# A change to a kernel

A Trainium2 kernel in raw Bass. Each change is traced through the code before it is run; then its result is given, and at the end why.

## The inputs

From the reference program:

~~~python
D_MODEL = 1024
BATCH = 1
SEQ = 512
DEPTH = 2
CHUNK = 64
Q_BLOCK = 128
RMS_EPS = 1e-6
ROPE_THETA = 500000.0
MLA_ROPE_THETA = 10000.0
MACARON_WEIGHT = 0.5
N_MOD = 9
D_FF = 2816
FOX_HEADS = 8
FOX_HD = 64
FOX_GATE_BIAS = 3.0
DSA_HEADS = 8
DSA_HD = 64
DSA_ROT = DSA_HD // 4
IDX_HEADS = 4
IDX_HD = 64
IDX_ROT = IDX_HD // 4
DSA_TOPK_MAX = 256
MLA_HEADS = 8
MLA_NOPE = 128
MLA_ROPE = 64
MLA_V = 128
MLA_Q_LORA = 384
MLA_KV_LORA = 256
MLA_DOWN = MLA_Q_LORA + MLA_KV_LORA + MLA_ROPE
HYB_SIZES = (FOX_HEADS * FOX_HD, FOX_HEADS * FOX_HD, FOX_HEADS * FOX_HD, FOX_HEADS,
             DSA_HEADS * DSA_HD, DSA_HEADS * DSA_HD, DSA_HEADS * DSA_HD,
             IDX_HEADS * IDX_HD, IDX_HEADS, IDX_HD)
HYB_IN = sum(HYB_SIZES)
HYB_OUT = FOX_HEADS * FOX_HD + DSA_HEADS * DSA_HD
N_EVEN = (DEPTH + 1) // 2
N_ODD = DEPTH // 2
D_FF_2 = 4 * D_MODEL
EPS = 1e-6
NEG_BIG = -1e30
M_HEADS = 4
M_DIM = D_MODEL // 16
M_WIDTH = M_HEADS * M_DIM
M_CONV = 4
M_CHUNK = 128
def setup_inputs(seed=0):
    out = dict(first_inputs(seed))
    for name, value in second_inputs(seed + 1).items():
        if name != "x":
            out[name + "_2"] = value
    return out
def setup_inputs(seed=0):
    import zlib
    import numpy as np
    out = dict(_drawn_inputs(seed))
    spreads = {}
    factors = {'norm_g': 5.083,
     'fox_b_f': 3.504,
     'mla_q_norm': 8.0,
     'mla_kv_norm': 8.0,
     'mlstm_norm_g_2': 8.0,
     'diff_q_norm_g_2': 7.515,
     'diff_k_norm_g_2': 7.57,
     'diff_subln_g_2': 4.37,
     'hgrn_lb_param_2': 3.283,
     'hgrn_norm_g_2': 8.0}
    for name, (base, spread) in spreads.items():
        noise = np.random.default_rng([zlib.crc32(name.encode()), seed]).standard_normal(out[name].shape)
        drawn = base * np.exp(spread * noise) if base else spread * noise
        out[name] = __import__('jax').numpy.asarray(drawn.astype(out[name].dtype))
    for name, factor in factors.items():
        out[name] = (out[name] * factor).astype(out[name].dtype)
    return out
~~~

## The kernel

This version passes the check below. Parts that the changes do not touch are left out, as marked.

~~~python
import math
from contextlib import ExitStack
import numpy as np
import concourse.bass as bass
from concourse import mybir
F32 = mybir.dt.float32
F32R = mybir.dt.float32r
I32 = mybir.dt.int32
U32 = mybir.dt.uint32
ALU = mybir.AluOpType
ACT = mybir.ActivationFunctionType
AX = mybir.AxisListType
P = 128
T = 512
NB = T // P
# ... lines 16 to 23 left out
TOPK = 128
NEG = -1e30
LOWEST = -3e38
RMS_EPS = 1e-6
FOX_H = 8
DSA_H = 8
# ... lines 30 to 54 left out
def slab_loop(eng, n, body, chains=(), unroll=RING, peel=None):
# ... lines 56 to 60 left out
    if turns >= 2:
        for ch, per in chains:
# ... lines 63 to 68 left out
        for ch, _ in chains:
# ... lines 70 to 76 left out
        self.it, self.per, self.base = None, 0, 0
    def enter(self, per):
        self.base, self.per = self.n, per
# ... lines 80 to 86 left out
        self.eng.wait_ge(self.sem, self.n if self.it is None else self.it * self.per + self.n)
class Place:
    def __init__(self, eng, sems):
        self.eng, self.sems = eng, sems
        self.slab = self.group = self.ada = 0
# ... lines 92 to 98 stand in the diff
        self.eng.wait_ge(self.sems(name), self.seen[name])
    def passed(self, name, n=1):
        self.seen[name] = self.seen.get(name, 0) + n
    def groups_taken(self):
        if self.group:
# ... lines 104 to 112 left out
FQ, FK, DQ, DK, IQ, IK, GT, FV, DV, DMASK = 0, 4, 8, 12, 16, 18, 19, 20, 24, 28
CQ, CKV, KR, QN, QR, KN, MV = 0, 3, 5, 6, 14, 18, 26
XQ, XK, XO, AQ, AK, HQ, HF, HG, GI, GF, XV, AV, HV, SP = 0, 2, 4, 6, 10, 14, 16, 18, 20, 21, 22, 24, 28, 30
def build(nc, x, small, consts, consts2, pos, adab, w, out):
    with ExitStack() as ctx:
        sems = {}
        def s(name):
            if name not in sems:
                sems[name] = ctx.enter_context(nc.semaphore(name))
            return sems[name]
# ... lines 123 to 128 left out
        def over(name, shape, base, chunk=0):
# ... lines 130 to 132 left out
        big = sb("big", [P, 32, T])
        wk = sb("wk", [P, 6, T])
        tabs = sb("tabs", [P, 4, T])
        ring = sb("ring", [P, RING, SLAB])
        S = sb("S", [P, 2, T])
        E = sb("E", [P, 4, T])
        ET = sb("ET", [P, 2, T])
# ... lines 140 to 148 left out
        rt = sb("rt", [P, T])
        rstd = sb("rstd", [P, T])
        sq = sb("sq", [P, 2, T])
        st = sb("st", [P, 64])
        stat = sb("stat", [P, 4, 4])
# ... lines 154 to 159 left out
        w_hi = over("w_hi", [P, 2, SLAB], "S")
# ... lines 161 to 165 left out
        LP = [ctx.enter_context(nc.psum_tensor(f"LP{i}", [P, 2, T], F32)) for i in range(2)]
        XB = [ctx.enter_context(nc.psum_tensor(f"XB{i}", [P, T], F32)) for i in range(4)]
        LPF = [t[:, :, :].rearrange("p a b -> p (a b)") for t in LP]
        rts, rstds = [rt[:, :], cst2[:, NCONST2:NCONST2 + T]], [rstd[:, :], cst2[:, NCONST2 + T:NCONST2 + 2 * T]]
        def cc(name, a=0, n=None):
            t, (o, wd) = (cst, COFF[name]) if name in COFF else (cst2, COFF2[name])
# ... lines 172 to 177 stand in the diff
            return sm[:, SOFF[name][0] + a:SOFF[name][0] + a + n]
        def blk(b):
            return slice(b * P, (b + 1) * P)
        def half(i):
            return slice(64 * (i % 2), 64 * (i % 2) + 64)
# ... lines 183 to 185 left out
        fv, dv = vals(FV, T), vals(DV, T)
        mv = [vals(MV + 2 * i, 256) for i in range(3)] + [tmpf[:, 0:1024].rearrange("p (t c) -> p t c", c=256)]
        xv, av, hv = vals(XV, 256), vals(AV, T), vals(HV, 256)
        def ffn_order(up, down, ada, more=0):
            return [(up + "a", FC // 2, DC * 256, ada, 1), (down + "a", DC, FC // 2 * P, more, 1),
                    (up + "b", FC // 2, DC * 256, ada, 1), (down + "b", DC, FC // 2 * P, 0, 1)]
        ORDER = ffn_order("gu00", "dn00", FC // 2, 2)
        ORDER += [("hyb", 10, DC * 256, 0, 1), ("hybv", 4, DC * 256, 0, 1), ("hybo", 4, DC * 256, 0, 0)]
# ... lines 194 to 197 left out
        for l in range(DEPTH):
            ORDER += [(f"in{l}", 11, DC * 256, 0, 1), (f"inv{l}", 4, DC * 256, 0, 1), (f"wo{l}", 4, DC * 256, 0, 0)]
            for part in "ab":
                ORDER += [(f"up{l}{part}", 8, DC * 256, 0, 1), (f"down{l}{part}", DC, 16 * P, 0, 1)]
        WIDTH = {name: (n, width, ada) for name, n, width, ada, _ in ORDER}
        CUT = {name for name, _, _, _, two in ORDER if two}
        CUT_SLABS, slabs = [], 0
        for name, n, width, _, two in ORDER:
            CUT_SLABS += [(slabs + k, width) for k in range(n if two else 0)]
            slabs += n
        def beside(pl, name):
            n, _, ada = WIDTH[name]
            return min(ada, N_ADA - (UP0 + 1) - pl.ada) if ada else 0
# ... lines 211 to 222 left out
        def _(sp):
# ... lines 224 to 232 left out
            def load_first(slab):
                name, _, width, _, _ = ORDER[0]
# ... lines 235 to 276 left out
        def _(pe):
            pl = Place(pe, s)
            def mm(o, lhsT, rhs, start=True, stop=True):
                return pe.matmul(o, lhsT=lhsT, rhs=rhs, start=start, stop=stop)
# ... lines 281 to 285 left out
            def linear(name, kind, src, after=None):
                n, width, _ = WIDTH[name]
# ... lines 288 to 332 left out
            def square_sum(n, weights):
                if pl.norm:
                    pe.wait_ge(s("rt_ready"), pl.norm)
                for c in range(n):
                    pe.wait_ge(s("sq_ready"), pl.sq + c + 1)
# ... lines 338 to 341 left out
            def square_sums(n, weights):
                for i in range(n) if isinstance(n, int) else n:
                    pe.wait_ge(s("rt_ready"), pl.norm - (i > 0))
                    pe.wait_ge(s("sq_ready"), pl.sq + 1)
                    mm(XB[i % 2][:, :], weights, sq[:, i % 2, :]).then_inc(s("sq_used"), 1)
                    pl.sq += 1
                    pl.norm += 1
            def total_sum():
# ... lines 350 to 354 left out
                mm(XB[0][:, :], cc("ones"), sq[:, (DC - 1) % 2, :], start=False).then_inc(s("total_ready"), 1)
# ... lines 356 to 386 left out
            def rotate(chunks, weights, ready=None):
                for i, c in enumerate(chunks):
                    if ready:
                        pl.got(ready)
                    if pl.rope + i >= 2:
                        pe.wait_ge(s("rope_done"), pl.rope + i - 1)
                    mm(XB[1 + (pl.rope + i) % 2][:, :], weights, big[:, c, :]).then_inc(s("rot_done"), 1)
                pl.rope += len(chunks)
            def attention(heads, score, val, hd, maps=1):
                per = P // hd
                n_units = heads * NB
                pl.groups_taken()
                if pl.rope:
                    pe.wait_ge(s("rope_done"), pl.rope)
                u0, p0, h0 = pl.unit, pl.prob, pl.head
                for n in range(n_units + 3):
                    if n < n_units:
                        hh, qb = divmod(n, NB)
                        for m in range(maps):
                            k = u0 + n * maps + m
                            if k >= 2:
                                pe.wait_ge(s("smax_done"), k - 1)
                            score(hh, m, qb, XB[k % 2]).then_inc(s("scores_done"), 1)
                    if 0 <= n - 2 < n_units:
                        i, qb = n - 2, (n - 2) % NB
                        k = p0 + i
                        if k >= 2:
                            pe.wait_ge(s("pt_done"), k - 1)
                        pe.wait_ge(s("probs_done"), k + 1)
                        src = wk[:, 4 + k % 2, :] if maps == 2 else E[:, k % 4, :]
                        for b in range(qb + 1):
                            last = pe.transpose(XB[2 + k % 2][:, blk(b)], src[:, blk(b)], cc("ident"))
                        last.then_inc(s("transposed"), 1)
                    if n >= 3:
                        i = n - 3
                        hh, qb = divmod(i, NB)
                        k, g = p0 + i, h0 + hh // per
                        if i % (per * NB) == 0 and g >= 2:
                            pe.wait_ge(s("o_taken"), g - 1)
                        pe.wait_ge(s("pt_done"), k + 1)
                        o = LP[0][half(hh) if per == 2 else slice(0, P), g % 2, blk(qb)]
                        for b in range(qb + 1):
                            last = mm(o, val(hh, b), ET[:, k % 2, blk(b)], start=b == 0, stop=b == qb)
                        last.then_inc(s("pv_done"), 1)
                pl.unit += n_units * maps
                pl.prob += n_units
                pl.head += heads // per
            pe.wait_ge(s("cond_ready"), 1)
            for a in range(UP0):
                o = XB[3][:, 2 * a:2 * a + 2]
                if a % 2 == 0:
                    wa = first_ada(pe, a)
                    for f in range(2):
                        for c in range(DC):
                            last = mm(o[:, f:f + 1], wa[:, c * 256 + f * P:c * 256 + f * P + P],
                                      csil[:, c:c + 1], start=c == 0, stop=c == DC - 1)
                else:
# ... lines 444 to 446 left out
                    for f in range(2):
                        last = mm(o[:, f:f + 1], ada_acc[:, f * P:(f + 1) * P], cc("ones", 0, 1))
# ... lines 449 to 452 left out
            ffn("gu00", "dn00")
            src = norm(u_hi1)
            linear("hyb", "fm", src)
            linear("hybv", "tm", src)
            rotate(list(range(DQ, DQ + 8)) + [IQ, IQ + 1, IK], cc("rot16"))
# ... lines 458 to 470 stand in the diff
                qb, i = n // IDX_H + 1, n % IDX_H
                if n >= 2:
                    pe.wait_ge(s("idx_relu"), n - 1)
                mm(XB[n % 2][:, 0:(qb + 1) * P], big[half(i), IQ + i // 2, blk(qb)],
# ... lines 475 to 486 stand in the diff
            ffn("gu10", "dn10")
            linear("mlad", "fm", norm(u_hi1))
            square_sum(3, cc("ones"))
            square_sum(2, cc("ones"))
            pl.got("latent_ready", 2)
# ... lines 492 to 494 left out
            rotate([KR] + list(range(QR, QR + 4)), cc("rot64"))
            def mla_score(hh, _, qb, bank):
                W = (qb + 1) * P
                mm(bank[:, 0:W], big[:, QN + hh, blk(qb)], big[:, KN + hh, 0:W], stop=False)
                return mm(bank[:, 0:W], big[half(hh), QR + hh // 2, blk(qb)], big[half(hh), KR, 0:W],
                          start=False)
            attention(MLA_H, mla_score, lambda hh, b: mv[hh // 2][:, b, blk(hh % 2)], P)
            pe.wait_ge(s("o_taken"), pl.head)
# ... lines 503 to 506 left out
            for l in range(DEPTH):
                src = norm(u_hi2)
                linear(f"in{l}", "fm", src)
                linear(f"inv{l}", "tm", src,
                       after=lambda k: square_sums(range(2 * k, 2 * k + 2), cc("blk64")))
# ... lines 512 to 533 left out
                for n in range(4 * NB + 1):
                    hh, b = divmod(n, NB)
                    if n < 4 * NB:
                        if b == 0:
                            if l * 4 + hh:
                                pe.wait_ge(s("g_taken"), l * 4 + hh)
                            mm(XB[0][:, :], cc("ident")[0:4, hh:hh + 1].to_broadcast([4, P]),
                               gate_row(slice(0, 4), 5)).then_inc(s("g_ready"), 1)
                        if u0 + n >= 2:
                            pe.wait_ge(s("ms_ready"), u0 + n - 1)
                        mm(XB[1 + n % 2][:, 0:T - b * P], big[half(hh), XK + hh // 2, blk(b)],
                           big[half(hh), XQ + hh // 2, b * P:T]).then_inc(s("mqk_done"), 1)
# ... lines 546 to 548 left out
                for cp in range(2):
                    if cp:
                        pl.got("em_taken")
                    mm(XB[3][:, :], cc("sel4", cp * P, P)[0:4, :], gate_row(slice(0, 4), 1)).then_inc(s("em_ready"), 1)
                    square_sum(1, cc("blk64"))
                pl.got("em_taken")
                for cp in range(2):
                    for step in range(10):
                        pl.got("z_ready")
                        for j in range(2):
# ... lines 559 to 562 left out
                            bank, z = XB[k % 4], E[r, step % 2, :]
# ... lines 564 to 595 left out
        def _(act):
            pl = Place(act, s)
            def f(o, i, fn, **kw):
                return act.activation(o, i, fn, **kw)
            def rms(srcs, size):
                for c, src in enumerate(srcs):
                    if pl.sq + c >= 2:
                        act.wait_ge(s("sq_used"), pl.sq + c - 1)
                    f(sq[:, c % 2, :], src, ACT.Square).then_inc(s("sq_ready"), 1)
                pl.sq += len(srcs)
                act.wait_ge(s("sq_used"), pl.sq)
                if pl.norm:
                    act.wait_ge(s("rstd_ready"), pl.norm)
                f(rt[:, :], XB[0][:, :], ACT.Sqrt, scale=1.0 / size, bias=cc("eps")).then_inc(s("rt_ready"), 1)
                pl.norm += 1
            def square_one(i, src):
                if pl.sq >= 2:
                    act.wait_ge(s("sq_used"), pl.sq - 1)
                f(sq[:, i % 2, :], src, ACT.Square).then_inc(s("sq_ready"), 1)
# ... lines 615 to 628 left out
            def high(q, it=0):
# ... lines 630 to 634 left out
                f(w_hi[:, q % 2, 0:width], ring[:, slot, 0:width], ACT.Copy).then_inc(s("w_high"), 1)
# ... lines 636 to 650 left out
            def high_input(dst, shift=None):
                for c in range(DC + 1):
# ... lines 653 to 657 left out
                    if c:
                        if shift is not None:
                            pl.got("u_shifted")
                        f(dst[:, c - 1, :], u[:, c - 1, :], ACT.Copy).then_inc(s("u_high"), 1)
                pl.tu += DC
            def hrms(per=1, cut_at=(7,), normed=False):
                if pl.norm:
                    act.wait_ge(s("total_ready"), pl.seen.get("total_ready", 0))
                for c in range(DC):
# ... lines 667 to 675 left out
                    f(sq[:, c % 2, :] if c else sqa, h[:, c, :], ACT.Square).then_inc(s("h_squared"), 1)
# ... lines 677 to 680 left out
                f(rt[:, :], XB[0][:, :], ACT.Sqrt, scale=1.0 / D, bias=cc("eps")).then_inc(s("rt_ready"), 1)
# ... lines 682 to 686 left out
            def ffn(l, j, up, down, per=1):
# ... lines 688 to 692 left out
                for part in "ab":
                    g0, s0 = pl.group, pl.slab
                    def silu(k, it):
                        act.wait_ge(s("lin_done"), at(s0 + k + 1, it, RING))
                        p = (g0 + k) % 2
                        f(tmp[:, p, 0:T], LP[p][:, 0, :], ACT.Silu).then_inc(s("silu_done"), 1)
# ... lines 699 to 702 left out
                    if up + part == "gu11a":
                        pl.got("lb_shifted")
                        f(st[:, 22:26], st[:, 18:22], ACT.Exp).then_inc(s("lb_exp"), 1)
                        pl.got("lam_dots")
                        f(st[:, 46:50], st[:, 42:46], ACT.Exp).then_inc(s("lam_exp"), 1)
# ... lines 708 to 710 left out
            def angles(first):
                for i in range(first, first + 2):
                    pl.got("ang_ready")
                    f(tabs[:, i, :], big[:, 26 + i % 2, :], ACT.Sin).then_inc(s("tab_ready"), 1)
            def attention(heads, scale, hd, maps=1):
                n_units = heads * NB
                u0, p0 = pl.unit, pl.prob
                for n in range(n_units + 2):
                    if n < n_units:
                        W = (n % NB + 1) * P
                        for m in range(maps):
                            k = u0 + n * maps + m
                            act.wait_ge(s("smax_done"), k + 1)
                            if maps == 2:
                                if p0 + n >= 2:
                                    act.wait_ge(s("probs_done"), p0 + n - 1)
                            elif p0 + n >= 4:
                                act.wait_ge(s("transposed"), p0 + n - 3)
                            e = (2 * (p0 + n) + m) % 4 if maps == 2 else (p0 + n) % 4
                            f(E[:, e, 0:W], S[:, k % 2, 0:W], ACT.Exp, scale=scale, bias=stat[:, k % 4, 0:1],
                              accum_out=stat[:, k % 4, 1:2]).then_inc(s("exp_done"), 1)
                    if n >= 2:
                        k = p0 + n - 2
                        W = ((n - 2) % NB + 1) * P
                        act.wait_ge(s("transposed"), k + 1)
                        if k >= 2:
                            act.wait_ge(s("pv_done"), k - 1)
# ... lines 738 to 743 stand in the diff
            act.wait_ge(s("x_in"), 16)
            ffn(0, 0, "gu00", "dn00")
            hrms()
            high_input(u_hi1, (3 * 1) * DC)
            high(pl.cut + 1)
            layer("hyb")
            layer("hybv", last=True)
            def log_sigmoid_parts(row):
                pl.got("gate_abs")
                r = slice(0, row)
                f(gate_row(r, 2), gate_row(r, 2), ACT.Exp, scale=-1.0).then_inc(s("scalar_chain"), 1)
                pl.got("scalar_chain")
                f(gate_row(r, 2), gate_row(r, 2), ACT.Ln, bias=1.0).then_inc(s("gate_ln"), 1)
            log_sigmoid_parts(8)
            for n in range(3 * IDX_H):
                act.wait_ge(s("idx_done"), n + 1)
                if n >= 2:
# ... lines 761 to 768 stand in the diff
            hrms()
            high_input(u_hi1, (N_MOD + 3 * 1) * DC)
            high(pl.cut + 1)
            layer("mlad", last=True)
# ... lines 773 to 778 left out
            attention(MLA_H, 192.0 ** -0.5, P)
# ... lines 780 to 783 left out
            for l in range(DEPTH):
# ... lines 785 to 809 left out
                act.wait_ge(s("o_taken"), 4 + 4 + 8 + 4 * (l + 1))
# ... lines 811 to 814 left out
                f(gate_row(slice(0, 4), 1), gate_row(slice(0, 4), 1), ACT.Exp, scale=-1.0).then_inc(s("em_rows"), 1)
                for n in range(4 * NB):
                    hh, b = divmod(n, NB)
                    pl.got("g_diag")
                    bias = tokw[:, 4 * b + hh:4 * b + hh + 1]
# ... lines 820 to 826 left out
                for cp in range(2):
                    f(big[:, HQ + cp, :], big[:, HQ + cp, :], ACT.Silu)
                    f(big[:, HG + cp, :], big[:, HG + cp, :], ACT.Silu)
                    f(wk[:, 4, :], big[:, HF + cp, :], ACT.Sigmoid, scale=-1.0).then_inc(s("scalar_chain"), 1)
# ... lines 831 to 834 left out
                    for step in range(1, 10):
# ... lines 836 to 838 left out
                        f(S[:, step % 2, :], wk[:, step % 2, :], ACT.Exp).then_inc(s("ex_ready"), 1)
# ... lines 840 to 855 left out
        def _(gp):
# ... lines 857 to 878 left out
            def low_hidden(n, per):
                g0, first = pl.group, pl.low
                pl.low += n // per
                def take(k, it):
                    p = (g0 + k) % 2
                    gp.wait_ge(s("h_high"), at(first + k + 1, it, RING))
                    a = k * per
                    hi, lo = (slice(c, c + per) if isinstance(it, int) else bass.ds(it * per * RING + c, per)
                              for c in (a, n + a))
                    src = tmp[:, p, (2 - per) * T:2 * T].rearrange("p (a b) -> p a b", a=per)
                    gp.tensor_tensor(big_r[:, lo, :], src, big_r[:, hi, :].bitcast(F32), ALU.subtract)\
                        .then_inc(s("h_cut"), 1)
                return take
            def squares(cut_at=(7,)):
                h0 = pl.seen.get("h_squared", 0)
                for c in range(1, DC):
# ... lines 895 to 902 left out
                    gp.tensor_tensor(sqa, sqa, sq[:, c % 2, :], ALU.add).then_inc(s("sq_added"), 1)
# ... lines 904 to 920 left out
            def turn(chunks, t):
                for i, c in enumerate(chunks):
# ... lines 923 to 926 left out
                    gp.tensor_tensor(S[:, k % 2, :], big[:, c, :], t, ALU.mult).then_inc(s("rope_cos"), 1)
# ... lines 928 to 972 left out
        def _(dve):
            pl = Place(dve, s)
            link = Chain(dve, s("vector_chain"))
            tt, ts, stt = dve.tensor_tensor, dve.tensor_scalar, dve.scalar_tensor_tensor
            def ada_acc_(a, it):
# ... lines 978 to 982 left out
                part = XB[2][:, 0:256]
# ... lines 984 to 996 left out
            def ada_take(a, it):
# ... lines 998 to 1002 left out
                tt(o, XB[3][:, 0:2], b, ALU.add).then_inc(s("ada_done"), 1)
            def take(name, body):
                n = WIDTH[name][0]
                n_ada = beside(pl, name)
                def one(k, it):
                    dve.wait_ge(s("lin_done"), at(pl.slab + k + 1, it, RING))
                    body(k, it, (pl.group + k) % 2)
                    if n_ada == n or k < n_ada:
                        ada_take(UP0 + pl.ada + k, it)
                        a = UP0 + 1 + pl.ada + k
                        if a < N_ADA or not isinstance(it, int):
                            ada_acc_(a, it)
                slab_loop(dve, n, one, chains=[(link, DC - 1)] if n_ada == n else (),
                          peel=4 if pl.slab == 0 else n_ada if 0 < n_ada < n else None)
                pl.slab += n
                pl.group += n
                pl.ada += n_ada
# ... lines 1020 to 1022 left out
            def root(i=0):
                dve.wait_ge(s("rt_ready"), pl.norm + 1)
                pl.norm += 1
                dve.reciprocal(rstds[i % 2], rts[i % 2]).then_inc(s("rstd_ready"), 1)
# ... lines 1027 to 1046 left out
            def cut_hidden(k, it, p, first, per, product):
# ... lines 1048 to 1052 left out
                ts(big_r[:, dyn(big, k, it, per, per), :], o, 1.0, None, ALU.mult).then_inc(s("h_high"), 1)
# ... lines 1054 to 1057 left out
            def position_table(i):
# ... lines 1059 to 1067 left out
                for freq, quarter in ((("invf16", 0), ("invf16", 1), ("invf64", 0), ("invf64", 1))[i],):
# ... lines 1069 to 1079 left out
                    ts(o, x1, 3.1415925, None, ALU.min).then_inc(s("ang_ready"), 1)
# ... lines 1081 to 1109 left out
            def ffn(l, j, up, down):
# ... lines 1111 to 1113 left out
                def add(k, it, p):
                    at_ = dyn(h, k, it, 1, 1)
                    o, g = h[:, at_, :], gate[:, at_]
                    stt(o, LP[p][:, 0:1, :], g, o, ALU.mult, ALU.add).then_inc(s(f"lin_taken{p}"), 1)
                for part in "ab":
                    take(up + part, hidden)
                    pl.silu += FC // 2
                    pl.low += FC // 2
                    if up + part == "gu10b":
                        ada_take(N_ADA - 1, 0)
                    if up + part == "gu11a":
                        second_block_constants()
                    if part == "a":
# ... lines 1127 to 1130 left out
                    take(down + part, add)
                    if up + part == "gu00a":
                        position_table(2)
                        position_table(3)
            def residual(l, j, name):
                mod_gate(l, j, 1.0)
                def add(k, it, p):
                    for i in range(2):
                        c = 2 * k + i
# ... lines 1140 to 1149 stand in the diff
                def body(k, it, p):
                    ts(dsts[k], LPF[p].rearrange("p (t c) -> p t c", c=256), 1.0, None, ALU.mult)\
                        .then_inc(s(f"lin_taken{p}"), 1)
                return body
            def turn(chunks, t):
                for i, c in enumerate(chunks):
                    k = pl.rope + i
                    dve.wait_ge(s("rot_done"), k + 1)
                    link(tt(wk[:, k % 2, :], t, XB[1 + k % 2][:, :], ALU.mult))
                    dve.wait_ge(s("rope_cos"), k + 1)
                    tt(big[:, c, :], wk[:, k % 2, :], S[:, k % 2, :], ALU.add).then_inc(s("rope_done"), 1)
                pl.rope += len(chunks)
                dve.wait_ge(s("rope_done"), pl.rope)
            def attention(heads, scale, hd, mask, dst, maps=1, lam=None, beside=None):
                per = P // hd
                n_units = heads * NB
                u0, p0, h0 = pl.unit, pl.prob, pl.head
                def out_of(g):
                    dve.wait_ge(s("pv_done"), p0 + (g + 1) * per * NB)
                    dve.tensor_copy(u[:, dst + g, :], LP[0][:, (h0 + g) % 2, :]).then_inc(s("o_taken"), 1)
                for n in range(n_units + 3):
                    if n < n_units:
                        qb = n % NB
                        W = (qb + 1) * P
                        for m in range(maps):
# ... lines 1175 to 1181 left out
                            ts(stat[:, k % 4, 0:1], stat[:, k % 4, 2:3], -scale, None, ALU.mult)\
                                .then_inc(s("smax_done"), 1)
                    if 1 <= n <= n_units:
                        i = n - 1
                        W = (i % NB + 1) * P
                        k = p0 + i
                        for m in range(maps):
                            q = u0 + i * maps + m
                            dve.wait_ge(s("exp_done"), q + 1)
                            link(dve.reciprocal(stat[:, q % 4, 3:4], stat[:, q % 4, 1:2]))
                        if maps == 1:
                            ts(E[:, k % 4, 0:W], E[:, k % 4, 0:W], stat[:, q % 4, 3:4], None, ALU.mult)\
                                .then_inc(s("probs_done"), 1)
                        else:
                            q0 = u0 + 2 * i
                            link(ts(stat[:, q % 4, 3:4], stat[:, q % 4, 3:4], lam, None, ALU.mult))
                            link(ts(wk[:, 3, 0:W], E[:, 2 * k % 4, 0:W], stat[:, q0 % 4, 3:4], None, ALU.mult))
                            if k >= 2:
                                dve.wait_ge(s("transposed"), k - 1)
                            stt(wk[:, 4 + k % 2, 0:W], E[:, (2 * k + 1) % 4, 0:W], stat[:, q % 4, 3:4],
                                wk[:, 3, 0:W], ALU.mult, ALU.add).then_inc(s("probs_done"), 1)
                    if beside and n < n_units:
                        beside(n)
                    if n >= 3 and (n - 2) % (per * NB) == 0:
                        out_of((n - 2) // (per * NB) - 1)
# ... lines 1207 to 1212 stand in the diff
                stt(gate_row(rows, 2), gate_row(rows, 0), -1.0, gate_row(rows, 0), ALU.mult, ALU.max).then_inc(s("gate_abs"), 1)
                pl.got("gate_ln")
                link(tt(gate_row(rows, 0), gate_row(rows, 1), gate_row(rows, 2), ALU.subtract))
            dve.wait_ge(s("small_in"), 16)
            dve.wait_ge(s("cond_ready"), 1)
# ... lines 1218 to 1220 left out
                ada_acc_(a, 0)
            dve.wait_ge(s("const_in"), 16)
            dve.wait_ge(s("bias_in"), 16)
            dve.wait_ge(s("ada_summed"), UP0)
            tt(mod[:, 0:2 * UP0], XB[3][:, 0:2 * UP0], modb[:, 0:2 * UP0], ALU.add).then_inc(s("ada_done"), UP0)
# ... lines 1226 to 1240 stand in the diff
                return cc("causal", T - W, W)
            def chunked(qb, W):
                return cc("chunk", T - W, W)
            def scores(qb):
                return wk[:, 2 + qb, 0:(qb + 1) * P]
            for qb in range(1, NB):
                W, sc = (qb + 1) * P, scores(qb)
                for i in range(IDX_H):
# ... lines 1249 to 1251 left out
                    if i == 0:
                        ins = ts(sc, S[:, n % 2, 0:W], iwc, None, ALU.mult)
                    else:
                        ins = stt(sc, S[:, n % 2, 0:W], iwc, sc, ALU.mult, ALU.add)
                    ins.then_inc(s("idx_used"), 1)
                    dve.wait_ge(s("idx_used"), n + 1)
                link(tt(sc, sc, chunked(qb, W), ALU.add))
            def select(r):
                qb, i = 1 + r // (TOPK // 8), r % (TOPK // 8)
                W, sc = (qb + 1) * P, scores(qb)
                work, eq = wk[:, 1, 0:W], wk[:, 2, 0:W]
                src = work if i else sc
                link(dve.max(st[:, 0:8], src))
                if i < TOPK // 8 - 1:
                    link(dve.match_replace(work, st[:, 0:8], src, LOWEST))
                    return
                thr = st[:, 7:8]
                link(ts(work, sc, thr, 0.0, ALU.is_gt, ALU.add, accum_out=st[:, 8:9]))
                link(ts(st[:, 9:10], st[:, 8:9], -1.0, float(TOPK), ALU.mult, ALU.add))
                link(ts(eq, sc, thr, None, ALU.is_equal))
# ... lines 1272 to 1286 stand in the diff
            mod_in(1, 1)
            take("mlad", plain(0))
            for c0, n, name in ((CQ, 3, "q_norm"), (CKV, 2, "kv_norm")):
                root()
                for c in range(n):
                    ins = stt(big[:, c0 + c, :], big[:, c0 + c, :], sp_(name, c), rstd[:, :], ALU.mult, ALU.mult)
                ins.then_inc(s("latent_ready"), 1)
                pl.got("latent_ready")
            take("mlaq", plain(QN))
            take("mlak", plain(KN))
            take("mlav", tokens(mv))
            turn([KR] + list(range(QR, QR + 4)), tabs[:, 2, :])
            attention(MLA_H, 192.0 ** -0.5, P, chunked, 0)
# ... lines 1300 to 1303 left out
            for l in range(DEPTH):
                init = 0.8 - 0.6 * math.exp(-0.3 * l)
                scale_in(u, sp_("norm1", l * DC, DC))
                take(f"in{l}", plain(0))
                pl.groups_taken()
                r4 = slice(0, 4)
# ... lines 1310 to 1355 left out
                for n in range(4 * NB + 1):
                    if n < 4 * NB:
                        hh, b = divmod(n, NB)
                        if b == 0:
                            pl.got("g_ready")
                            dve.tensor_copy(wk[:, hh % 2, :], XB[0][:, :]).then_inc(s("g_taken"), 1)
# ... lines 1362 to 1364 left out
                    if n:
                        i = n - 1
                        hh, b = divmod(i, NB)
                        W = T - b * P
# ... lines 1369 to 1375 left out
                for cp in range(2):
                    pl.got("em_ready")
                    dve.tensor_copy(wk[:, 2, :], XB[3][:, :]).then_inc(s("em_taken"), 1)
# ... lines 1379 to 1382 left out
                    tt(u[:, cp, :], wk[:, 3, :], LP[0][:, cp, :], ALU.mult).then_inc(s("m_mix"), 1)
# ... lines 1384 to 1387 left out
                for cp in range(2):
# ... lines 1389 to 1408 left out
                    for step in range(10):
                        if 1 <= step < 9:
                            exponents(step + 1)
                        for j in range(2):
                            k = (l * 2 + cp) * 20 + 2 * step + j
                            bank = XB[k % 4]
# ... lines 1415 to 1431 left out
                    dve.tensor_copy(u[:, 6 + cp, :], LP[0][:, cp, :]).then_inc(s("h_mix"), 1)
# ... lines 1433 to 1444 left out
                def add1(k, it, p):
                    o = h[:, dyn(h, k, it, 1, 1), :]
                    tt(o, o, LP[p][:, 0:1, :], ALU.add).then_inc(s(f"lin_taken{p}"), 1)
# ... lines 1448 to 1453 left out
def _const_table(lam):
# ... lines 1455 to 1465 left out
    for name, half in (("rot16", 8), ("rot64", 32)):
# ... lines 1467 to 1482 left out
        same = i[:, None] // (2 * b) == i[None, :] // (2 * b)
        lv.append((same & (i[:, None] // b % 2 == 0) & (i[None, :] // b % 2 == 1)) * 1.0)
    put("levels", np.concatenate(lv, 1))
    for name, rot, theta in (("invf16", 16, 500000.0), ("invf64", 64, 10000.0)):
        half = rot // 2
# ... lines 1488 to 1493 left out
    half = 8
# ... lines 1495 to 1504 left out
        for half in range(2):
# ... lines 1506 to 1516 left out
def kernel(**inp):
# ... lines 1518 to 1521 left out
    def put(name, v, at=0, rows=P):
# ... lines 1523 to 1541 left out
    W = {"ada": np.concatenate([_fm(a["ada_w"][l]) for l in range(DEPTH)])}
# ... lines 1543 to 1571 left out
        for i, part in enumerate("ab"):
# ... lines 1573 to 1595 left out
~~~

## The check

Each version is built for the chip and then run in the instruction-level simulator with its race detector on. The run must end, and the outputs must be finite and agree with the reference within bounds. A version can fail by a data race, a semaphore race, a deadlock, NaN or inf, wrong values, a read of memory that it has not written, or a refusal by the build. The simulator fills memory that was never written with NaN and refuses most reads of bytes that still belong to an earlier tile. The race detector takes semaphore waits and drains, with what follows from them, as order. Queue order serves between TensorE's matmuls and transposes, except in the row-tile case below; on another engine it does not order a compute instruction's write after an earlier compute instruction's read, whatever the distance. It also counts as data races, when nothing orders them, two engines on one PSUM bank and 32-partition quadrant, reads included; two matmuls from different row tiles of one tiling mode into one bank and quadrant; and two Pool instructions in which different Q7 cores both read or both write the same 16 partitions, the cores being counted from each operand's start partition. A wait on an engine's compute instruction covers its earlier compute instructions. Most reads of SBUF or PSUM bytes last written under another tensor's name are refused, padding included.

## Change 1, to the kernel above

~~~diff
--- before.py
+++ after.py
@@ -92,7 +92,7 @@
         self.cut = 0
         self.low = 0
         self.norm = self.sq = self.silu = self.tu = self.ur = 0
-        self.rope = self.unit = self.prob = self.head = 0
+        self.rope = self.unit = self.prob = self.head = self.duo = 0
         self.seen = {}
     def got(self, name, n=1):
         self.seen[name] = self.seen.get(name, 0) + n
@@ -172,6 +172,8 @@
             return t[:, o + a:o + (wd if n is None else a + n)]
         def gate_row(rows, i):
             return tmpf[rows, i * T:(i + 1) * T] if i < 4 else tabs[rows, i - 2, :]
+        def cum_tile(hh):
+            return u[:, 4 + hh, :] if hh < 4 else (rt[:, :], rstd[:, :], tabs[:, 0, :], tabs[:, 1, :])[hh - 4]
         def ones_row(rows, n=T):
             return cc("ones", 0, 1)[rows, :].to_broadcast([rows.stop - rows.start, n])
         def sp_(name, a=0, n=1):
@@ -458,13 +460,52 @@
             for b in range(NB):
                 last = mm(XB[3][:, 4 * b:4 * b + 4], big[32:36, GT, blk(b)], cc("ident")[32:36, 32:36])
             last.then_inc(s("iw_raw"), 1)
-            def fox_score(hh, _, qb, bank):
+            def fox_scores(g, qb, banks):
+                W, d = (qb + 1) * P, slice(qb * P, (qb + 1) * P)
+                for j in range(2):
+                    mm(banks[j][:, 0:W], big[half(j), FQ + g, blk(qb)], big[half(j), FK + g, 0:W], stop=False)
+                for part in range(2):
+                    for j in range(2):
+                        r = half(part + j)
+                        last = mm(banks[j][:, d], cc("ident")[r, :], big[r, DMASK, P:2 * P], start=False,
+                                  stop=part == 1)
+                        if part:
+                            last.then_inc(s("duo_scores"), 1)
+            def dsa_scores(g, qb, banks):
                 W = (qb + 1) * P
-                r, o = half(hh), bank[:, 0:(qb + 1) * P]
-                mm(o, big[r, FQ + hh // 2, blk(qb)], big[r, FK + hh // 2, 0:W], stop=False)
-                one = cc("ident")[0:8, hh:hh + 1]
-                mm(o, gate_row(slice(0, 8), 3)[:, blk(qb)], one.to_broadcast([8, W]), start=False, stop=False)
-                return mm(o, one.to_broadcast([8, P]), gate_row(slice(0, 8), 0)[:, 0:W], start=False)
+                for j in range(2):
+                    mm(banks[j][:, 0:W], big[half(j), DQ + g, blk(qb)], big[half(j), DK + g, 0:W])\
+                        .then_inc(s("duo_scores"), 1)
+            def duo_attention(pairs, scores, val):
+                n_steps = pairs * NB
+                for n in range(n_steps + 3):
+                    if n < n_steps:
+                        k = pl.duo + n
+                        if k >= 2:
+                            pe.wait_ge(s("duo_max"), 2 * (k - 1))
+                        scores(n // NB, n % NB, XB[2 * (k % 2):2 * (k % 2) + 2])
+                    if 0 <= n - 2 < n_steps:
+                        k, qb = pl.duo + n - 2, (n - 2) % NB
+                        if k >= 1:
+                            pe.wait_ge(s("duo_pt"), k)
+                        pe.wait_ge(s("duo_probs"), 2 * (k + 1))
+                        for j in range(2):
+                            for b in range(qb + 1):
+                                last = pe.transpose(LP[1][:, j, blk(b)], E[:, 2 * (k % 2) + j, blk(b)], cc("ident"))
+                        last.then_inc(s("duo_transposed"), 1)
+                    if n >= 3:
+                        k, (g, qb) = pl.duo + n - 3, divmod(n - 3, NB)
+                        if qb == 0 and pl.head + g >= 2:
+                            pe.wait_ge(s("o_taken"), pl.head + g - 1)
+                        pe.wait_ge(s("duo_pt"), k + 1)
+                        pt = sq if k % 2 else ET
+                        for b in range(qb + 1):
+                            for j in range(2):
+                                last = mm(LP[0][half(j), (pl.head + g) % 2, blk(qb)], val(2 * g + j, b),
+                                          pt[:, j, blk(b)], start=b == 0, stop=b == qb)
+                        last.then_inc(s("pv_duo"), 1)
+                pl.duo += n_steps
+                pl.head += pairs
             pl.groups_taken()
             pe.wait_ge(s("rope_done"), pl.rope)
             for n in range(3 * IDX_H):
@@ -475,12 +516,14 @@
                    big[half(i), IK, 0:(qb + 1) * P]).then_inc(s("idx_done"), 1)
             pe.wait_ge(s("idx_relu"), 3 * IDX_H)
             pl.got("cum_ready")
-            attention(FOX_H, fox_score, lambda hh, b: fv[:, b, 64 * hh:64 * hh + 64], 64)
-            def dsa_score(hh, _, qb, bank):
-                r = half(hh)
-                return mm(bank[:, 0:(qb + 1) * P], big[r, DQ + hh // 2, blk(qb)],
-                          big[r, DK + hh // 2, 0:(qb + 1) * P])
-            attention(DSA_H, dsa_score, lambda hh, b: dv[:, b, 64 * hh:64 * hh + 64], 64)
+            for hh in range(FOX_H):
+                if hh >= 4:
+                    pe.wait_ge(s("cum_taken"), hh - 3)
+                mm(XB[hh % 4][:, :], cc("ident")[0:8, hh:hh + 1].to_broadcast([8, P]),
+                   gate_row(slice(0, 8), 1)).then_inc(s("cum_spread"), 1)
+            pe.wait_ge(s("cum_taken"), FOX_H)
+            duo_attention(FOX_H // 2, fox_scores, lambda hh, b: fv[:, b, 64 * hh:64 * hh + 64])
+            duo_attention(DSA_H // 2, dsa_scores, lambda hh, b: dv[:, b, 64 * hh:64 * hh + 64])
             pe.wait_ge(s("o_taken"), pl.head)
             linear("hybo", "fm", lambda c: u[:, c, :])
             ffn("gu01", "dn01")
@@ -738,6 +781,26 @@
                         f(ET[:, k % 2, 0:W], XB[2 + k % 2][:, 0:W], ACT.Copy).then_inc(s("pt_done"), 1)
                 pl.unit += n_units * maps
                 pl.prob += n_units
+            def duo_attention(pairs):
+                n_steps = pairs * NB
+                for n in range(n_steps + 2):
+                    if n < n_steps:
+                        k, W = pl.duo + n, (n % NB + 1) * P
+                        if k >= 2:
+                            act.wait_ge(s("duo_transposed"), k - 1)
+                        for j in range(2):
+                            e = 2 * (k % 2) + j
+                            act.wait_ge(s("duo_max"), 2 * k + j + 1)
+                            f(E[:, e, 0:W], S[:, j, 0:W], ACT.Exp, scale=-1.0, bias=stat[:, e, 0:1],
+                              accum_out=stat[:, e, 1:2]).then_inc(s("duo_exp"), 1)
+                    if n >= 2:
+                        k, W = pl.duo + n - 2, ((n - 2) % NB + 1) * P
+                        act.wait_ge(s("duo_transposed"), k + 1)
+                        if k >= 2:
+                            act.wait_ge(s("pv_duo"), k - 1)
+                        pt = sq if k % 2 else ET
+                        f(pt[:, :, 0:W], LP[1][:, :, 0:W], ACT.Copy).then_inc(s("duo_pt"), 1)
+                pl.duo += n_steps
             act.wait_ge(s("small_in"), 16)
             f(csil[:, :], sp_("cond", 0, DC), ACT.Silu).then_inc(s("cond_ready"), 1)
             act.wait_ge(s("early_in"), 16)
@@ -761,8 +824,11 @@
                     act.wait_ge(s("idx_used"), n - 1)
                 W = (n // IDX_H + 2) * P
                 f(S[:, n % 2, 0:W], XB[n % 2][:, 0:W], ACT.Relu, scale=0.125).then_inc(s("idx_relu"), 1)
-            attention(FOX_H, 0.125, 64)
-            attention(DSA_H, 0.125, 64)
+            for hh in range(FOX_H):
+                act.wait_ge(s("cum_spread"), hh + 1)
+                f(cum_tile(hh), XB[hh % 4][:, :], ACT.Copy).then_inc(s("cum_taken"), 1)
+            duo_attention(FOX_H // 2)
+            duo_attention(DSA_H // 2)
             skip("hybo")
             ffn(0, 2, "gu01", "dn01", 2)
             ffn(1, 0, "gu10", "dn10")
@@ -1140,10 +1206,11 @@
                         ins = stt(h[:, c, :], LP[p][:, i, :], gate[:, c:c + 1], h[:, c, :], ALU.mult, ALU.add)
                     ins.then_inc(s(f"lin_taken{p}"), 1)
                 take(name, add)
-            def plain(dst0):
+            def plain(dst0, scaled=(), scale=1.0):
                 def body(k, it, p):
                     ts(big[:, bass.ds(it * 2 * RING + 2 * k + dst0, 2) if not isinstance(it, int)
-                           else slice(dst0 + 2 * k, dst0 + 2 * k + 2), :], LP[p][:, :, :], 1.0, None, ALU.mult)\
+                           else slice(dst0 + 2 * k, dst0 + 2 * k + 2), :], LP[p][:, :, :],
+                       scale if k in scaled else 1.0, None, ALU.mult)\
                         .then_inc(s(f"lin_taken{p}"), 1)
                 return body
             def tokens(dsts):
@@ -1207,6 +1274,38 @@
                 pl.unit += n_units * maps
                 pl.prob += n_units
                 pl.head += heads // per
+            def duo_attention(pairs, bias, dst, beside=None):
+                n_steps = pairs * NB
+                def out_of(g):
+                    dve.wait_ge(s("pv_duo"), pl.duo + (g + 1) * NB)
+                    dve.tensor_copy(u[:, dst + g, :], LP[0][:, (pl.head + g) % 2, :]).then_inc(s("o_taken"), 1)
+                for n in range(n_steps + 3):
+                    if n < n_steps:
+                        k, (g, qb) = pl.duo + n, divmod(n, NB)
+                        W = (qb + 1) * P
+                        for j in range(2):
+                            e = 2 * (k % 2) + j
+                            dve.wait_ge(s("duo_scores"), 2 * k + j + 1)
+                            if k:
+                                dve.wait_ge(s("duo_exp"), 2 * (k - 1) + j + 1)
+                            dve.tensor_tensor_reduce(
+                                out=S[:, j, 0:W], in0=XB[e][:, 0:W], in1=bias(2 * g + j, qb, W), scale=1.0,
+                                scalar=-LOWEST, op0=ALU.add, op1=ALU.min, accum_out=stat[:, e, 0:1])\
+                                .then_inc(s("duo_max"), 1)
+                    if 1 <= n <= n_steps:
+                        k, W = pl.duo + n - 1, ((n - 1) % NB + 1) * P
+                        e = 2 * (k % 2)
+                        dve.wait_ge(s("duo_exp"), 2 * (k + 1))
+                        link(dve.reciprocal(stat[:, e:e + 2, 3:4], stat[:, e:e + 2, 1:2]))
+                        for j in range(2):
+                            ts(E[:, e + j, 0:W], E[:, e + j, 0:W], stat[:, e + j, 3:4], None, ALU.mult)\
+                                .then_inc(s("duo_probs"), 1)
+                    if beside and n < n_steps:
+                        beside(n)
+                    if n >= 3 and (n - 2) % NB == 0:
+                        out_of((n - 2) // NB - 1)
+                pl.duo += n_steps
+                pl.head += pairs
             def log_sigmoid(src, rows, bias):
                 link(ts(gate_row(rows, 0), src, bias, None, ALU.add))
                 link(ts(gate_row(rows, 1), gate_row(rows, 0), 0.0, None, ALU.min))
@@ -1226,15 +1325,15 @@
             ffn(0, 0, "gu00", "dn00")
             pl.got("tab_ready", 4)
             mod_in(0, 1)
-            take("hyb", plain(0))
+            take("hyb", plain(0, (2, 3), -0.125))
             take("hybv", tokens([fv[:, :, 0:256], fv[:, :, 256:512], dv[:, :, 0:256], dv[:, :, 256:512]]))
             turn(list(range(DQ, DQ + 8)) + [IQ, IQ + 1, IK], tabs[:, 0, :])
             r8 = slice(0, 8)
             log_sigmoid(big[0:8, GT, :], r8, sp_("foxb")[0:8, :])
-            link(dve.tensor_tensor_scan(gate_row(r8, 1), ones_row(r8), gate_row(r8, 0), 0.0,
-                                        ALU.mult, ALU.add))
-            link(ts(gate_row(r8, 3), gate_row(r8, 1), 8.0, None, ALU.mult))
-            ts(gate_row(r8, 0), gate_row(r8, 1), -8.0, None, ALU.mult).then_inc(s("cum_ready"), 1)
+            link(ts(big[:, DMASK, P:2 * P], cc("causal", T - P, P), -1.0, None, ALU.mult))
+            link(ts(big[:, DMASK, 0:P], cc("chunk", T - P, P), -1.0, None, ALU.mult))
+            dve.tensor_tensor_scan(gate_row(r8, 1), ones_row(r8), gate_row(r8, 0), 0.0,
+                                   ALU.mult, ALU.add).then_inc(s("cum_ready"), 1)
             pl.got("iw_raw")
             link(ts(tokw[:, :], XB[3][:, 0:16], 0.5, None, ALU.mult))
             def causal(qb, W):
@@ -1272,15 +1371,14 @@
                 link(dve.tensor_tensor_scan(sc, ones_row(slice(0, P), W), eq, 0.0, ALU.mult, ALU.add))
                 link(stt(sc, sc, st[:, 9:10], eq, ALU.is_le, ALU.mult))
                 link(tt(sc, sc, work, ALU.add))
-                link(ts(big[:, DMASK + qb, 0:W], sc, -NEG, NEG, ALU.mult, ALU.add))
-            rounds, units = (NB - 1) * TOPK // 8, FOX_H * NB
+                link(ts(big[:, DMASK + qb, 0:W], sc, NEG, -NEG, ALU.mult, ALU.add))
+            rounds, units = (NB - 1) * TOPK // 8, FOX_H // 2 * NB
             def select_beside(n):
                 for r in range(rounds * n // units, rounds * (n + 1) // units):
                     select(r)
-            attention(FOX_H, 0.125, 64, causal, 0, beside=select_beside)
-            def selected(qb, W):
-                return big[:, DMASK + qb, 0:W] if qb else chunked(0, P)
-            attention(DSA_H, 0.125, 64, selected, 4)
+            dve.wait_ge(s("cum_taken"), FOX_H)
+            duo_attention(FOX_H // 2, lambda hh, qb, W: cum_tile(hh)[:, 0:W], 0, beside=select_beside)
+            duo_attention(DSA_H // 2, lambda hh, qb, W: big[:, DMASK + qb, 0:W], 4)
             residual(0, 1, "hybo")
             ffn(0, 2, "gu01", "dn01")
             ffn(1, 0, "gu10", "dn10")
~~~

### Trace

1. Hunks in order.
- `Place` gains the counter `duo`.
- `cum_tile(hh)`: `u[:, 4..7]`, `rt`, `rstd`, `tabs[:, 0]`, `tabs[:, 1]`.
- PE: `fox_scores`, `dsa_scores`, `duo_attention`. Scores go to `XB[0..3]`, transposes to `LP[1]`, PV to `LP[0]`. It reads `sq`/`ET`. Semaphores `duo_*`, `pv_duo`.
- PE: 8 broadcast matmuls into `XB[hh % 4]` (`cum_spread`, `cum_taken`).
- ACT `duo_attention`: Exp from `S` to `E`, copy `LP[1]` to `sq`/`ET`.
- ACT: copies `XB[hh % 4]` to `cum_tile`.
- `plain` gains a scale.
- DVE `duo_attention` with `tensor_tensor_reduce`.
- `hyb` groups (2, 3) scaled by -0.125, negated masks in `big[:, DMASK]`, the scan signals `cum_ready`.
- `select` mask sign, `units`, calls.

2. Which chunks take the scale? `plain(0)` writes `slice(dst0 + 2 * k, dst0 + 2 * k + 2)`. Groups: k=0,1 are chunks 0-3 (FQ=0), k=2,3 are chunks 4-7 (FK=4), k=4,5 are chunks 8-11 (DQ=8), k=6,7 are chunks 12-15 (DK=12). `take("hyb", plain(0, (2, 3), -0.125))` scales FK only. The scaling assumes k is the absolute slab index; `slab_loop` is left out. In a rolled loop k would be a ring position, and a 10-slab loop would then scale by k modulo RING. The test `k in scaled` ignores `it`, so the printed code means absolute groups 2 and 3.

3. FOX values. The bank holds -0.125 q·k, plus on the diagonal ident[r,:]^T @ `big[r, DMASK, P:2P]` for both halves. j=0 takes r = half(0), half(1); j=1 takes half(1), half(0). The sum is the negated causal block, +1e30 where masked. DVE adds `cum_tile(hh)[:, 0:W]` = cum[key]. So S = -(0.125 qk) + cum_k + mask, reduced by min from `-LOWEST` = 3e38. ACT computes exp(-S + min S) = exp(logit - max), with logit = 0.125 qk - cum_k. The old logit was 0.125(qk + 8 cum_q - 8 cum_k), and the cum_q term is constant along a row and cancels. FOX agrees.

4. DSA values. `dsa_scores` multiplies `big[half(j), DQ + g]` by `big[half(j), DK + g]`. These are chunks 8-15, written with scale 1.0 under step 2; the rotation in `turn` is linear and adds no factor. DVE uses `scale=1.0`, `op1=ALU.min`, and ACT uses `scale=-1.0`. The mask is 0 for sc=1 and +1e30 for sc=0, from `ts(..., sc, NEG, -NEG, mult, add)`, which is consistent. The probabilities become exp(-qk + min qk), a softmax of -qk, where the old call `attention(DSA_H, 0.125, 64)` gave a softmax of +0.125 qk. Sign and scale are both lost. Could a rolled loop repair it? With k a ring position and RING=4, slabs 2, 3, 6, 7 would be scaled: FK and DK. Both attentions would then be right. Ten slabs at unroll 4 give `turns` = 2, the `if turns >= 2` branch is the rolled one, and the slice there is `bass.ds(it * 2 * RING + 2 * k + dst0, 2)`, so k is a ring position. Slabs 8, 9 (IQ, IK, GT) would stay unscaled. The pair (2, 3) fits RING=4 exactly, and this corrects step 2's reading. RING's value is left out. The semantics of `at(..., it, RING)` support the position reading. With RING=3, other slabs would be scaled, which is wrong. The values hinge on an unprinted constant, so no fault is shown here.

5. Row tiles. In `fox_scores`, banks[0] is first written from rows 0-63 and banks[1] from rows 64-127, both with K=64. Then part 0 writes bank0 from rows 0-63 and bank1 from rows 64-127. Part 1 writes bank0 from `half(1)`, rows 64-127, and bank1 from `half(2)`, rows 0-63. `cc("ident")[r, :]` is K=64, M=128, the same tiling mode as the score matmul. So bank0, in all four quadrants over columns `d`, receives a write from row tile 0 (part 0) and then one from row tile 64 (part 1). Between them stands only the matmul for bank1. No `wait_ge` lies inside `fox_scores`, and the `duo_scores` increments sit on the part 1 matmuls. The Trainium skill page "PSUM — Partial Sum Buffer" states that different row tiles may not access one bank at once and that software must synchronise them. The check counts queue order as no order across row tiles of one tiling mode in one bank and quadrant. This pair occurs at k=0, g=0, qb=0, on `XB[0]` columns 0-127, and on every FOX step. It is a PSUM bank conflict.

6. Is anything met earlier? Broadcast matmuls: hh=0 writes `XB[0]` after the wait on `idx_relu` 12. hh=3 writes `XB[3]`, last read by DVE's `ts(tokw, XB[3][:, 0:16])`. That read comes after `cum_ready` is raised, so `cum_ready` does not cover it. ACT's relu n≥2 waits `idx_used` n-1, which DVE raises after the linked `tokw` read. PE's wait on `idx_relu` 12 therefore follows it, and the read is covered. hh=4..7 wait `cum_taken` 1..4, the copy of the same bank.

7. `cum_tile` writes on ACT follow `cum_spread`, hence `cum_ready`, which comes after DVE's `turn` waited `rope_done`. That wait covers DVE's reads of `tabs[:, 0]` and `rstd`, and the GpSimd table reads through `rope_cos`. `u[:, 4..7]` was read by the earlier `linear` matmuls, which `cum_spread` covers on PE. DSA's `out_of` overwrites `u[:, 4 + g]` after `pv_duo`, which follows the `duo_max` of all FOX steps through PE's waits. These close. DMASK=28 lies outside `dv` (chunks 24-27), and its writes are linked before the scan that raises `cum_ready`.

8. Pipeline counts. PE at step k waits `duo_max` 2(k-1), so the reduces of step k-2 on the same banks are done: k=2 waits 2, k=31 waits 60. DVE waits `duo_exp` 2(k-1)+j+1 before rewriting `S[:, j]`. ACT waits `duo_transposed` k-1 before rewriting `E[e]`. PE transposes wait `duo_pt` k for `LP[1]` and `duo_probs` 2(k+1). The ACT copy waits `pv_duo` k-1 for `pt`. At n=16 and 17 ACT drains the copies of k=14 and 15, and DVE runs `out_of(3)` at n=18. All waits point backwards, so there is no cycle. `o_taken` reaches 8, matching the `4 + 4` in `4 + 4 + 8`. The PV matmuls in `LP[0]` are column tiles in separate quadrants with K=128. `dsa_scores` keeps one row tile per bank. The score matmul at step k+2 on a bank is ordered behind earlier ones by the `duo_max` wait.

9. `tensor_tensor_reduce` has one PSUM input and one SBUF input, both from partition 0, which is legal for DVE. The ACT copy reads two banks of `LP[1]`, which trn2 permits in one instruction. The builder's handling of these arguments is not printed.

10. Weighing. The row-tile pair of step 5 is certain on every schedule and is met at the first FOX score step. The scale question of step 4 is only possible and would show at the end of the run. The run is expected to fail with a data race on `XB[0]`.

Verdict before the run: it fails with a data race (chance of passing: 14 in 100).

### Result

The version failed with a data race.

~~~text
PsumBankConflict: PSUM bank conflict (core 0): PE WRITE(XB0) and the earlier PE WRITE(XB0) both use PSUM bank 4, partitions 0-31, and nothing orders them: the earlier instruction is PE instruction #2610 and engine PE is only synchronized with PE instructions through #2607. PSUM collision: two Tensor Engine matmuls from different row tiles (stationary operands at SBUF partitions 0 and 64, tiling mode 64x128) write the same PSUM bank quadrant (partitions 0-127 and 0-127) without ordering. The PE array runs different row tiles of one tiling mode concurrently; on trn2 this is NRT error 1004 (PSUM_COLLISION) at 4 or more fp32 columns per matmul and silently wrong sums at 1-2 columns.
Prior Instruction I-3988 :  PE Matmult out=[dt.float32@XB0_set:[[512, 128], [1, 128]]] in=[dt.float32@big_51_set+14464:[[16384, 64], [1, 128]], dt.float32@cst_60_set+131:[[1923, 64], [1, 128]]] start_tensor_calc=False stop_tensor_calc=False tile_size=(64, 128) tile_position=(0, 0) 
Current Instruction I-3990 :  PE Matmult out=[dt.float32@XB0_set:[[512, 128], [1, 128]]] in=[dt.float32@big_51_set+1063040:[[16384, 64], [1, 128]], dt.float32@cst_60_set+123203:[[1923, 64], [1, 128]]] start_tensor_calc=False stop_tensor_calc=True tile_size=(64, 128) tile_position=(64, 0)  update:S[duo_scores]++1
~~~

## Trying a fix

Step 5 found it: I-3988 is part 0 on `XB[0]` from row tile 0, I-3990 (`duo_scores`) part 1 from row tile 64, both 64x128, unordered. The repair must add the whole mask without a second row tile: one K=128 matmul per bank, another tiling mode.

~~~diff
--- before.py
+++ after.py
@@ -465,11 +465,7 @@
                 for j in range(2):
                     mm(banks[j][:, 0:W], big[half(j), FQ + g, blk(qb)], big[half(j), FK + g, 0:W], stop=False)
-                for part in range(2):
-                    for j in range(2):
-                        r = half(part + j)
-                        last = mm(banks[j][:, d], cc("ident")[r, :], big[r, DMASK, P:2 * P], start=False,
-                                  stop=part == 1)
-                        if part:
-                            last.then_inc(s("duo_scores"), 1)
+                for j in range(2):
+                    mm(banks[j][:, d], cc("ident"), big[:, DMASK, P:2 * P], start=False)\
+                        .then_inc(s("duo_scores"), 1)
             def dsa_scores(g, qb, banks):
                 W = (qb + 1) * P
~~~

The full identity gives the same mask sum in one matmul. `mla_score` already follows K=128 with K=64 in one bank, so queue order should serve between the modes. `duo_scores` still rises twice per step, and each bank keeps one 64-row tile. The remaining risk is step 4's scale: DSA values are right only if the left-out loop makes `k` a position in a ring of four, which is likely. A pass is expected. Chance of passing: 80 in 100.

The patched version passed the check.

The run confirms that the row-tile fault is gone and that no second one followed in the simulator; the patched version was not run on a chip. The patch cures the fault, adds no wait and gives up nothing of the change; no other printed place needs mending. The "must" in the plan for the repair is too strict: a semaphore wait between the two row tiles' matmuls on each bank would also have ordered them. The forecast's ring of four was a guess at left-out lines: the pass bears out the scaling of DK but shows neither `slab_loop` nor RING.

## Why change 1 failed

The deciding rule is in the message and in the Trainium skill, "PSUM — Partial Sum Buffer": different row tiles may not access one bank at once, and software must order them. `banks[1]` has the mirrored pair. Before the change, each `fox_score` call used one `half(hh)` tile and 8-row matmuls from partition 0, a different tiling mode; the `smax_done` wait stood between two calls on one bank.

A chip would be harmed: these matmuls write 128 fp32 columns, and the same page reports error 1004 from 4 columns up (not run on a chip).

The trace in hindsight. Step 5 decided it, and it holds.

Step 2 is false in "scales FK only" and "the printed code means absolute groups 2 and 3". The patched version keeps `plain(0, (2, 3), -0.125)` and matches the reference, which needs DK (slabs 6, 7) scaled too. Step 4 withdrew that reading; its "Sign and scale are both lost" holds only under it. Step 4's RING=4 and `turns` = 2 rest on the left-out `slab_loop` and RING; the pass makes them likely. The pass also settles step 9's doubt about the builder accepting `tensor_tensor_reduce`.

To carry over. When a matmul is split along K into row tiles or paired heads are interleaved, list for each PSUM bank the start partition of every stationary operand that writes it. Two different row tiles of one tiling mode into one bank and quadrant need a semaphore wait or an explicit drain between them, or the second row tile must be avoided, for example by one full 128-row matmul as here.
